# A change to a kernel

A Trainium2 kernel in raw Bass. Each change is traced through the code before it is run; then its result is given, and at the end why.

## The inputs

From the reference program:

~~~python
D_MODEL = 1024
BATCH = 1
SEQ = 256
DEPTH = 2
CHUNK = 64
Q_BLOCK = 128
ROPE_THETA = 500000.0
HEAD_DIM = 64
MLA_HEADS = 8
DIFF_HEADS = 4
FOX_HEADS = 4
D_MIX = (MLA_HEADS + DIFF_HEADS + FOX_HEADS) * HEAD_DIM
MLA_Q_RANK = 384
MLA_KV_RANK = 256
MLA_NOPE = 64
MLA_ROPE = 32
MLA_V = HEAD_DIM
DIFF_QK = HEAD_DIM // 2
DIFF_V = HEAD_DIM
DIFF_ROT = DIFF_QK // 4
DIFF_W = DIFF_HEADS * HEAD_DIM
FOX_W = FOX_HEADS * HEAD_DIM
IN_SPLITS = (MLA_Q_RANK, MLA_KV_RANK, MLA_ROPE,
             DIFF_W, DIFF_W, DIFF_W,
             FOX_W, FOX_W, FOX_W, FOX_HEADS)
IN_COLS = MLA_Q_RANK + MLA_KV_RANK + MLA_ROPE + 3 * DIFF_W + 3 * FOX_W + FOX_HEADS
N_EXPERTS = 16
N_GROUPS = 4
GROUP_SIZE = N_EXPERTS // N_GROUPS
TOP_K = 2
D_EXPERT = 512
DEEPNORM_ALPHA = (2 * DEPTH) ** 0.25
DEEPNORM_BETA = (8 * DEPTH) ** -0.25
LN_EPS = 1e-5
RMS_EPS = 1e-6
NEG_INF = -1e30
F32 = jnp.float32
D_FF = 2816
FFN_RESIDUAL = 0.5
SSD_HEADS = 16
SSD_HEAD_DIM = 64
SSD_GROUPS = 2
WINDOW = 128
def setup_inputs(seed=0):
    out = dict(first_inputs(seed))
    for name, value in second_inputs(seed + 1).items():
        if name != "x":
            out[name + "_2"] = value
    return out
def setup_inputs(seed=0):
    import zlib
    import numpy as np
    out = dict(_drawn_inputs(seed))
    spreads = {}
    factors = {'mla_q_norm_g': 8.0,
     'mla_kv_norm_g': 3.213,
     'diff_lam_k1': 3.323,
     'diff_subln_g': 2.715,
     'mem_norm_2': 7.332,
     'mem_knorm_2': 8.0,
     'ssd_conv_b_2': 3.858,
     'attn_bqkv_2': 4.569,
     'attn_qnorm_2': 7.84,
     'attn_knorm_2': 8.0,
     'attn_sinks_2': 18.825,
     'attn_bo_2': 4.142,
     'xattn_norm_2': 8.0,
     'xattn_qnorm_2': 8.0}
    for name, (base, spread) in spreads.items():
        noise = np.random.default_rng([zlib.crc32(name.encode()), seed]).standard_normal(out[name].shape)
        drawn = base * np.exp(spread * noise) if base else spread * noise
        out[name] = jnp.asarray(drawn.astype(out[name].dtype))
    for name, factor in factors.items():
        out[name] = (out[name] * factor).astype(out[name].dtype)
    return out
~~~

## The kernel

This version passes the check below. Parts that the changes do not touch are left out, as marked.

~~~python
# ... lines 1 to 5 stand in the diff
import concourse.bass as bass
from concourse import mybir
F32 = mybir.dt.float32
F32R = mybir.dt.float32r
I32 = mybir.dt.int32
ACT = mybir.ActivationFunctionType
ALU = mybir.AluOpType
AXX = mybir.AxisListType.X
D, T, DEPTH, HD = 1024, 256, 2, 64
F, NE, FE = 2816, 16, 512
CW = 2048
NS, NR = 3, 3
# ... lines 18 to 46 left out
    hi = (np.asarray(x, np.float32).view(np.uint32) & 0xFFFFF000).view(np.float32)
# ... lines 48 to 66 left out
        at, i = 64 * (h % 2) + 32 * (h // 2 % 2), h // 4
# ... lines 68 to 78 left out
    at, out = 0, {}
# ... lines 80 to 101 left out
    at = 0
# ... lines 103 to 108 left out
    return sum(c for _, c in ROWS[stage])
# ... lines 110 to 118 left out
def pack_moving(W, wide=512):
    K, N = W.shape
    return [W[k0 * 128:(k0 + n) * 128, n0:n0 + w].reshape(n, 128, w).transpose(1, 0, 2).reshape(-1)
            for n0, w, k0, n in plan_moving(K, N, wide)]
def pack_still(W):
    return W.reshape(2, 128, 4, 128).transpose(1, 2, 0, 3).reshape(-1)
def pack_pair(G, U, f):
    g = G[:, f * 128:(f + 1) * 128].reshape(-1, 128, 128).transpose(1, 0, 2)
    u = U[:, f * 128:(f + 1) * 128].reshape(-1, 128, 128).transpose(1, 0, 2)
    return np.stack([g, u], axis=1).reshape(-1)
def pack_down(W, f):
    return W[f * 128:(f + 2) * 128].reshape(2, 128, -1).transpose(1, 0, 2).reshape(-1)
def plan_gated(nf):
    out = []
    for f in range(0, nf, 2):
        out += [("gu", f), ("gu", f + 1)]
        if f >= 2:
# ... lines 136 to 142 stand in the diff
    x = np.concatenate([G[:, f * 128:(f + 2) * 128], U[:, f * 128:(f + 2) * 128]], axis=1)
    return x[half * 512:(half + 1) * 512].reshape(4, 128, 512).transpose(1, 0, 2).reshape(-1)
def pack_experts(G, U, W):
    nf = FE // 128
    return [pack_quad(G[f // nf], U[f // nf], f % nf - f % 2, f % 2) if kind == "gu" else pack_down(W[f // nf], f % nf)
            for kind, f in plan_experts()]
def sizes_moving(K, N, wide=512):
    return [w * n for _, w, _, n in plan_moving(K, N, wide)]
WZ = 352
STREAM = []
for _l in range(DEPTH):
# ... lines 154 to 158 left out
STREAM += [("mem_wkv", sizes_moving(D, 2 * D)), ("ffn10", [CW] * len(plan_gated(F // 128))),
# ... lines 160 to 168 left out
        at, cols = 0, {}
# ... lines 170 to 242 left out
Mark = namedtuple("Mark", "sem value")
# ... lines 244 to 249 left out
class Clerk:
# ... lines 251 to 257 left out
    def tick(self, *keys, sem=None, by=1):
        sem = sem or self.name
        self.n[sem] += by
        for key in keys:
            self.K.at[key] = Mark(sem, self.n[sem])
        return self.K.sem[sem], by
# ... lines 264 to 266 left out
    def need(self, *keys):
        out = []
        for key in keys:
            if key is None or self.dry:
                continue
            if isinstance(key, list):
                out += self.need(*key)
                continue
            sem, value = key if isinstance(key, Mark) else self.K.at[key]
            if value > self.seen.get(sem, 0):
                self.seen[sem] = value
                out.append((self.K.sem[sem], value))
        return out
    def end(self, stage):
        self.K.at["end", stage, self.name] = self.last
    def chunk(self, name):
        i = self.chunks
        assert self.K.chunks[i][0] == name, (self.K.chunks[i], name)
        self.chunks += 1
        return i
# ... lines 287 to 292 left out
        after = Counter(c.n)
# ... lines 294 to 334 left out
    for _ in steps:
        pass
def mixed(main, side, places):
    at = 0
# ... lines 339 to 350 left out
def placed(plan):
    steps, places = [], []
    for x in plan:
        if x is None:
            places.append(len(steps))
        else:
            steps.append(x)
    return steps, places
def bc(ap, axis, n):
    ap = ap.unsqueeze(axis)
    shape = list(ap.shape)
    shape[axis] = n
    return ap.broadcast_to(shape)
def r3(ap, b):
    return ap.rearrange("p (a b) -> p a b", b=b)
# ... lines 366 to 379 stand in the diff
        def sb(name, n, dt=F32):
            return ctx.enter_context(nc.sbuf_tensor(name, [128, n], dt))
        self.stage = [sb(f"stage{i}", CW // 2) for i in range(2 * NS)]
        self.hi = [sb(f"hi{i}", CW, F32R) for i in range(NR)]
        self.lo = [sb(f"lo{i}", CW, F32R) for i in range(NR)]
        self.thi = sb("thi", 8 * T, F32R)
        self.tlo = sb("tlo", 8 * T, F32R)
        self.ahi = sb("ahi", 4 * T, F32R)
        self.alo = sb("alo", 4 * T, F32R)
        self.X = sb("X", 2 * D)
# ... lines 390 to 400 left out
        self.bank = [ctx.enter_context(nc.psum_tensor(f"bank{i}", [128, 512], F32)) for i in range(8)]
        names = ("pe", "act", "dve", "pool", "hi", "lo", "used", *(f"ld{i}" for i in range(2 * NS)),
                 "d_const", "d_mask", "d_x", "d_x1", "d_rw", "d_row", "d_ln", "d_late", "d_out")
        self.sem = {n: ctx.enter_context(nc.semaphore("s_" + n)) for n in names}
        self.at = {}
        self.ident = self.c("ident")
        self.zto = self.c("zto")
        self.tri, self.ones = self.zto[:, 128:256], self.zto[:, 256:384]
# ... lines 409 to 429 left out
    def row(self, stage, name):
# ... lines 431 to 434 left out
    def room(self, at, n, count=None):
        if count is None:
            return self.scr[:, at:at + n]
        return [self.scr[:, at + i * n:at + (i + 1) * n] for i in range(count)]
    def round_room(self, at, n):
        return self.scr_r[:, at:at + n]
    def load(self, s, c, i):
        name, at, n = self.chunks[i]
        for p, (x, y) in enumerate(((0, n // 2), (n // 2, n))):
# ... lines 444 to 448 left out
            s.dma_start(self.stage[b][:, :y - x], src).then_inc(*c.tick(("ld", i, p), sem=f"ld{b}", by=16))
    def split_act(self, a, c):
        i = c.splits
        c.splits += 1
        if i >= len(self.chunks):
            return
        n = self.chunks[i][2]
        for p, (x, y) in enumerate(((0, n // 2), (n // 2, n))):
            for w in c.need(("ld", i, p), ("used", i - NR) if i >= NR else None):
                a.wait_ge(*w)
            a.activation(self.hi[i % NR][:, x:y], self.stage[(2 * i + p) % (2 * NS)][:, :y - x], ACT.Copy).then_inc(
                *c.tick(("hi", i, p), sem="hi"))
    def split_dve(self, v, c):
        i = c.splits
        c.splits += 1
        if i >= len(self.chunks):
            return
        n = self.chunks[i][2]
        for p, (x, y) in enumerate(((0, n // 2), (n // 2, n))):
            for w in c.need(("ld", i, p), ("hi", i, p), ("used", i - NR) if i >= NR else None):
                v.wait_ge(*w)
            v.tensor_tensor(self.lo[i % NR][:, x:y], self.stage[(2 * i + p) % (2 * NS)][:, :y - x],
                            self.hi[i % NR][:, x:y].bitcast(F32), ALU.subtract).then_inc(
                *c.tick(("lo", i, p), sem="lo"))
# ... lines 473 to 477 left out
    def moving_pe(self, t, c, S, name, Kd, N, ready, free, src=None, turned=False, pairs=PAIRS, wide=512, quarters=None,
                  part=slice(None)):
        thi, tlo = src or (self.thi, self.tlo)
        np_ = len(pairs)
        kt = Kd // 128
        plan = plan_moving(Kd, N, wide)[part]
        turn0 = plan[0][0] // wide
        for n0, w, k0, n in plan:
# ... lines 486 to 496 left out
            def products(js, tts):
                for j in js:
                    for tt in tts:
                        xs = slice((k0 + j) * T + tt * 128, (k0 + j) * T + tt * 128 + 128)
                        ws = slice(j * w, (j + 1) * w)
# ... lines 502 to 515 left out
                m.then_inc(*c.tick(("used", i), *([(S, name, "mm", turn, 1)] if full else []), sem="used"))
            elif early:
# ... lines 518 to 521 left out
                m.then_inc(*c.tick(("used", i), *([(S, name, "mm", turn, tt) for tt in range(2)] if full else []),
                                   sem="used"))
            elif full:
                products(range(n), [0]).then_inc(*c.tick((S, name, "mm", turn, 0)))
                products(range(n), [1]).then_inc(*c.tick(("used", i), (S, name, "mm", turn, 1), sem="used"))
            else:
                products(range(n), range(2)).then_inc(*c.tick(("used", i), sem="used"))
            yield
    def pair_pe(self, t, c, S, name, f, bank, ready, free, turned=False):
        i = c.chunk(name)
        hi, lo = self.hi[i % NR], self.lo[i % NR]
        for x in c.need(("hi", i, 1), ("lo", i, 1), free, None if turned else ready):
            t.wait_ge(*x)
        def part(s, ks):
            out = self.bank[bank][:, s * T:(s + 1) * T]
            for k in ks:
                ws = slice((s * 8 + k) * 128, (s * 8 + k + 1) * 128)
# ... lines 539 to 550 left out
        part(1, range(8)).then_inc(*c.tick(("used", i), (S, "prod", f), sem="used"))
    def quad_pe(self, t, c, S, name, f, ready, free):
        i = c.chunk(name)
        hi, lo = self.hi[i % NR], self.lo[i % NR]
        for x in c.need(("hi", i, 1), ("lo", i, 1), free if f % 2 == 0 else None, ready):
            t.wait_ge(*x)
        for j in range(2):
            for s in range(2):
                out = self.bank[4 + (f - f % 2 + j) % 4][:, s * T:(s + 1) * T]
                for kk in range(4):
                    k = 4 * (f % 2) + kk
                    ws = slice(kk * 512 + (2 * s + j) * 128, kk * 512 + (2 * s + j + 1) * 128)
# ... lines 563 to 566 left out
        m.then_inc(*c.tick(("used", i), *([(S, "prod", f - 1), (S, "prod", f)] if f % 2 else []), sem="used"))
    def turn_pe(self, t, c, S, tag, src, kts, ready, free, b0=4, strip=None):
# ... lines 569 to 579 left out
    def turn_act(self, a, c, S, tag, kts, scale=None, free=None, hi=None, b0=4):
        hi = self.thi if hi is None else hi
# ... lines 582 to 593 left out
    def turn_dve(self, v, c, S, tag, kts, scale=None, free=None, hi=None, lo=None, b0=4, part=slice(None)):
        hi = self.thi if hi is None else hi
        lo = self.tlo if lo is None else lo
# ... lines 597 to 612 left out
    def turned(S, tag, kts=8):
        return [(S, tag, "lo", n) for n in range((kts + 1) // 2)]
# ... lines 615 to 629 left out
        for tt in range(2):
# ... lines 631 to 633 left out
            g.tensor_tensor(st[:, 15:16], st[:, 14:15], self.c("half")[:, :1], ALU.pow).then_inc(*c.tick((S, "rstd", tt)))
    def ln_scaled(self, v, c, S, src):
        for tt in range(2):
# ... lines 637 to 649 left out
        for tt in range(2):
# ... lines 651 to 674 left out
        for tt in range(2):
            self.rms_act(a, c, S, ("n", tt), src[tt], 1, D, ready[tt], 64 + 8 * tt, junk)
    def rms_x_dve(self, v, c, S, src, out):
        for tt in range(2):
# ... lines 679 to 684 left out
        for tt in range(2):
# ... lines 686 to 701 left out
    def heads_act(self, a, c, S, tag, n, width, dst, banks, p0=0, free=None):
# ... lines 703 to 710 left out
    def heads_dve(self, v, c, S, tag, n, width, dst, banks, p0=0, free=None):
# ... lines 712 to 729 left out
    def strips_act(self, a, c, S, tag, dst, bank, free=None):
# ... lines 731 to 733 left out
    def strips_dve(self, v, c, S, tag, dst, bank, free=None):
        for w in c.need((S, tag, "tp"), free):
            v.wait_ge(*w)
        v.tensor_copy(dst[:, 0:2 * T], self.bank[bank][:, :]).then_inc(*c.tick((S, tag, "ev")))
# ... lines 738 to 747 left out
    def attention_pe(self, t, c, S, units, ready, free, sc, pt, lean=False, order=None):
# ... lines 749 to 792 left out
    def attention_dve(self, v, c, S, units, pt, st2=None, lean=False, order=None):
        for u, p in order or self.parts(len(units)):
            unit = units[u]
            H, nk = len(unit["heads"]), unit["nk"]
            per, nt, dv, scale = unit.get("per", 512 // nk), nk // 128, unit["dv"], unit["scale"]
            c0 = 96 + 80 * (u % 2)
            m, s, x, b = (self.st[:, c0 + 16 * i:c0 + 16 * i + H] for i in range(4))
            if p == 1:
# ... lines 801 to 808 left out
                if "shift" in unit:
                    v.scalar_tensor_tensor(m, m, scale, unit["shift"], ALU.mult, ALU.add).then_inc(*c.tick())
                    for w in c.need(c.last):
                        v.wait_ge(*w)
                    v.tensor_tensor(b, unit["shift"], m, ALU.subtract).then_inc(*c.tick((S, "bias", u)))
                elif "sink" in unit:
                    v.scalar_tensor_tensor(r3(m, H // 2), r3(m, H // 2), scale, unit["sink"], ALU.mult, ALU.max).then_inc(
# ... lines 816 to 818 left out
                    v.tensor_tensor(r3(x, H // 2), unit["sink"], r3(m, H // 2), ALU.subtract).then_inc(*c.tick())
                    v.tensor_scalar(b, m, -1.0, None, ALU.mult).then_inc(*c.tick((S, "bias", u)))
                else:
                    v.tensor_scalar(b, m, -scale, None, ALU.mult).then_inc(*c.tick((S, "bias", u)))
# ... lines 823 to 839 left out
            elif p == 4:
                hp = 512 // dv
                for i in range((H + hp - 1) // hp):
# ... lines 843 to 847 left out
                    if "lam" in unit:
# ... lines 849 to 852 left out
                        v.tensor_tensor(r3(unit["out"], dv), o8[:, 0:hb:2, :], o8[:, 1:hb:2, :], ALU.subtract).then_inc(
# ... lines 854 to 861 left out
    def attention_act(self, a, c, S, units, sc, pt, order=None):
        for u, p in order or self.parts(len(units)):
            unit = units[u]
            H, nk, scale = len(unit["heads"]), unit["nk"], unit["scale"]
# ... lines 866 to 877 left out
            elif p == 3:
                for w in c.need((S, "pT", u, 0), (S, "o", u - 2) if u > 1 else None):
                    a.wait_ge(*w)
                a.activation(pt[u % 2][:, 0:512], self.bank[4][:, :], ACT.Copy).then_inc(*c.tick((S, "pt", u, 0)))
            yield
    def gated_pe(self, t, c, S, name, plan, ready, turned, free4, free0, aside=None, quad=False):
        nf = max(f for k, f in plan if k == "gu") + 1
        for kind, f in plan:
            if kind == "gu" and quad:
                self.quad_pe(t, c, S, name, f, ready if f == 0 else None,
                             [(S, "out", f - 4), (S, "out", f - 3)] if f >= 4 else [free4[f, 4 + f], free4[f + 1, 5 + f]]
                             if f % 2 == 0 else None)
                continue
            if kind == "gu":
                self.pair_pe(t, c, S, name, f, 4 + f % 4, ready if f == 0 else None,
                             (S, "out", f - 4) if f >= 4 and (f, 4 + f % 4) not in free4 else free4[f, 4 + f % 4],
                             turned and f == 0)
                if aside:
                    aside(f)
                continue
            i = c.chunk(name)
            hi, lo = self.hi[i % NR], self.lo[i % NR]
            for w in c.need(("hi", i, 1), ("lo", i, 1), [(S, "alo", f + j) for j in range(2)],
                            free0 if f == 0 else None):
                t.wait_ge(*w)
            last = f + 2 == nf
            for tt in range(2):
                for j, half in [(j, h) for h in range(2) for j in range(2)] if last else [(j, h) for j in range(2) for h in range(2)]:
                    at = ((f + j) % 4) * T + tt * 128
                    xs = slice(at, at + 128)
                    ws = slice(j * D + half * 512, j * D + half * 512 + 512)
                    out = self.bank[tt * 2 + half][:, :]
                    t.matmul(out, self.ahi[:, xs], hi[:, ws], start=(f + j == 0), stop=False)
                    t.matmul(out, self.ahi[:, xs], lo[:, ws], start=False, stop=False)
                    m = t.matmul(out, self.alo[:, xs], hi[:, ws], start=False, stop=(f + j == nf - 1))
                    if last and j == 1 and (tt, half) != (1, 1):
# ... lines 914 to 934 stand in the diff
                                (S, "alo", f - 4) if f >= 4 else None):
                    a.wait_ge(*w)
                a.activation(self.ahi[:, sl], val[f % 4], ACT.Copy).then_inc(*c.tick((S, "ahi", f)))
            if aside:
                aside(f)
    def gated_pool(self, g, c, S, plan, at, gate, aside=None):
        sil = self.room(at, T, 4)
        for kind, f in plan:
            if kind == "gu":
                for w in c.need((S, "sil", f)):
                    g.wait_ge(*w)
# ... lines 946 to 981 stand in the diff
            self.split_dve(v, c)
        if not full:
            return
        for tt in range(2):
            x = self.x(tt)[:, n0:n0 + w]
            for y in c.need((S, name, "mm", turn, tt), c.last):
                v.wait_ge(*y)
            v.tensor_tensor(x, x, self.bank[PAIRS[turn % 2][tt]][:, :w], ALU.add).then_inc(
                *c.tick((S, name, "ev", turn, tt), (S, "x", tt), (S, "y", tt, turn)))
            if bias is not None:
# ... lines 992 to 994 left out
    def add_act(self, a, c, name):
        for _ in self.pieces(c, name, D, D):
            self.split_act(a, c)
# ... lines 998 to 1001 left out
        for tt in range(2):
# ... lines 1003 to 1013 left out
    def rstd(self, tt):
        return self.st[:, 65 + 8 * tt:66 + 8 * tt]
# ... lines 1016 to 1018 left out
    def rms_turn_dve(self, v, c, S, before, gain, at):
        xn = self.room(at, D, 2)
        for tt in range(2):
# ... lines 1022 to 1024 left out
            v.tensor_scalar(xn[tt], self.x(tt), self.rstd(tt), None, ALU.mult).then_inc(*c.tick((S, "xn", tt)))
# ... lines 1026 to 1029 left out
    def turn_rows_pe(self, t, c, S, tag, src, ready, free):
        for tt in range(2):
            for n in range(4):
# ... lines 1033 to 1037 left out
                m.then_inc(*c.tick((S, tag, "tp", n)))
    def raw_turn_pe(self, t, c, S, before, free):
        for n in range(4):
# ... lines 1041 to 1046 left out
            m.then_inc(*c.tick((S, "n", "tp", n)))
    def raw_turn_act(self, a, c, S, before, gain, junk):
        self.turn_act(a, c, S, "n", 8, scale=gain)
        self.half_squares_act(a, c, S, before, junk)
    def raw_turn_dve(self, v, c, S, gain):
        self.turn_dve(v, c, S, "n", 8, scale=gain)
        for tt in range(2):
            self.half_means_dve(v, c, S, tt)
    def begin_act(self, a, c):
        for _ in range(NR - 1):
# ... lines 1057 to 1059 left out
        xs = self.mixer_rooms()["y"]
        for tt in range(2):
# ... lines 1062 to 1076 left out
        at = q_at + 4096
        proj = self.room(0, IN_COLS, 2)
        R = {"proj": proj, "q": self.room(q_at, 768, 2),
             "v": self.room(q_at + 3072, 512, 2), "att": self.room(at, 1024, 4),
             "qT": self.room(at + 4096, 8 * T), "kT": self.room(at + 6144, 8 * T),
             "fqT": self.room(at + 8192, 2 * T), "fkT": self.room(at + 9216, 2 * T), "y": self.room(at + 8192, D, 2)}
# ... lines 1083 to 1092 left out
    def mixer_units(self, l, S):
        R = self.mixer_rooms()
# ... lines 1095 to 1097 left out
        def unit(tt, heads, out, m, kT_, qT_, place, **kw):
# ... lines 1099 to 1130 left out
            kind = {"banked": paired} if "lam" in kw else {"banked": forgetting} if "shift" in kw else {"scores": scores}
# ... lines 1132 to 1136 left out
        for tt, hs in ((0, range(8)), (1, range(4)), (1, range(4, 8))):
            units.append(unit(tt, list(hs), R["o_diff"], 128, kT, qT,
                              lambda h: (32 * (h // 2), 32 * (h // 2) + 32, h % 2 * T), scale=32 ** -0.5, lam=self.lam[:, 2:3],
                              ready=[(S, "dq", "ev"), (S, "dk", "ev")],
                              v=vals(lambda k: col(k, "dv"), hs[0] // 2, 2)))
        for tt in (0, 1):
            units.append(unit(tt, list(range(4)), R["o_fox"], 384, fkT, fqT,
                              lambda h: (64 * (h // 2), 64 * (h // 2) + 64, h % 2 * T), per=2, scale=0.125, shift=cum[tt],
                              ready=[(S, "fq", "ev"), (S, "fk", "ev"), (S, "cum"), (S, "lb")],
                              v=vals(lambda k: col(k, "fv"), 0)))
        for tt, hs in ((0, range(8)), (1, range(4)), (1, range(4, 8))):
            units.append(unit(tt, list(hs), R["o_mla"], 128, kT, qT, lambda h: (0, 96, h * T), scale=96 ** -0.5,
                              ready=[self.heads(S, "hq", 8), *[(S, "hk", "ev", n) for n in range(6)]],
# ... lines 1150 to 1158 left out
        for tt in range(2):
            self.rms_act(a, c, S, ("dn", tt), o[tt], 4, 64, (S, "o", 2), 80 + 8 * tt, self.gb_[:, 1088:1152])
    def diff_means_dve(self, v, c, S):
        for tt in range(2):
            self.rms_dve(v, c, S, ("dn", tt), 4, 64, 1e-6, 80 + 8 * tt)
    def diff_pow(self, g, c, S):
        for tt in range(2):
# ... lines 1166 to 1168 left out
        for tt in range(2):
# ... lines 1170 to 1179 left out
        hi, lo = self.hi[i % NR], self.lo[i % NR]
# ... lines 1181 to 1194 left out
        S, (before, ln, src) = f"mix{l}", self.before_mixer(l)
        R = self.mixer_rooms()
# ... lines 1197 to 1199 left out
        ev = lambda name, turn: [(S, name, "ev", turn, tt) for tt in range(2)]
# ... lines 1201 to 1204 left out
        for i, _ in enumerate(self.moving_pe(t, c, S, wi_a, D, 1024, x, [(None, None)] * 2, turned=True)):
# ... lines 1206 to 1259 left out
        for tt in range(2):
# ... lines 1261 to 1267 left out
        for tt in range(2):
# ... lines 1269 to 1272 left out
        S, (before, ln, src) = f"mix{l}", self.before_mixer(l)
        R = self.mixer_rooms()
# ... lines 1275 to 1306 left out
        for i, _ in enumerate(proj_in(wi_a, 1024, 0)):
# ... lines 1308 to 1384 left out
        for _ in self.pieces(c, wo_a, 512, D):
            self.split_act(a, c)
        y = R["y"]
        for half in range(2):
# ... lines 1389 to 1413 left out
        for tt in range(2):
# ... lines 1415 to 1445 left out
        S, (before, ln, src) = f"mix{l}", self.before_mixer(l)
        R = self.mixer_rooms()
        proj, q, vv, qT, kT, y = (R[n] for n in ("proj", "q", "v", "qT", "kT", "y"))
        col = lambda tt, i: self.col(proj, tt, i)
        row = lambda n: self.row("mla", n)
# ... lines 1451 to 1486 left out
        for i, _ in enumerate(proj_in(wi_a, 1024, 0)):
# ... lines 1488 to 1579 left out
            v.tensor_copy(vv[1], self.bank[7][:, :]).then_inc(*c.tick((S, ukv, "ev", 0, 1)))
# ... lines 1581 to 1601 left out
        for turn, n0, w, full in self.pieces(c, wo_a, 512, D):
# ... lines 1603 to 1621 left out
        S = f"mix{l}"
        R = self.mixer_rooms()
        for i, at in ((0, 64), (1, 72)):
# ... lines 1625 to 1642 left out
        S, R = f"moe{l}", self.moe_rooms(l)
# ... lines 1644 to 1650 left out
        S, R = f"moe{l}", self.moe_rooms(l)
# ... lines 1652 to 1657 left out
        S, R = f"moe{l}", self.moe_rooms(l)
# ... lines 1659 to 1664 left out
        S, M = f"moe{l}", f"mix{l}"
# ... lines 1666 to 1677 left out
        S, R = f"moe{l}", self.moe_rooms(l)
# ... lines 1679 to 1686 left out
        S, R, M = f"moe{l}", self.moe_rooms(l), f"mix{l}"
# ... lines 1688 to 1696 left out
        R = {"es": self.room(0, 2048), "xT": self.room(2048, 8 * T), "mm": self.room(4096, D, 2)}
# ... lines 1698 to 1716 left out
        last = l == DEPTH - 1
# ... lines 1718 to 1721 left out
        S, R = f"moe{l}", self.moe_rooms(l)
# ... lines 1723 to 1735 left out
        S, R = f"moe{l}", self.moe_rooms(l)
# ... lines 1737 to 1740 left out
        for tt in range(2):
# ... lines 1742 to 1766 left out
        S, R = f"moe{l}", self.moe_rooms(l)
# ... lines 1768 to 1792 left out
        S, R = f"moe{l}", self.moe_rooms(l)
# ... lines 1794 to 1809 left out
        for tt in range(2):
# ... lines 1811 to 1833 left out
        for tt in range(2):
# ... lines 1835 to 1873 left out
        for tt in range(2):
# ... lines 1875 to 1879 left out
        for turn, n0, w, full in self.pieces(c, "mem_wkv", D, 2 * D, part=slice(2, None)):
# ... lines 1881 to 1893 left out
        S, R = f"moe{l}", self.moe_rooms(l)
# ... lines 1895 to 1905 left out
        S, R = f"moe{l}", self.moe_rooms(l)
# ... lines 1907 to 1936 left out
        S, R = f"moe{l}", self.moe_rooms(l)
# ... lines 1938 to 1940 left out
        for tt in range(2):
# ... lines 1942 to 1958 left out
        S, R = f"moe{l}", self.moe_rooms(l)
# ... lines 1960 to 1965 left out
        S, R = f"moe{l}", self.moe_rooms(l)
# ... lines 1967 to 2000 left out
    def compact_pe(self, t, c, l):
# ... lines 2002 to 2004 left out
        def turn(p):
            for w in c.need((V, "val", p), (V, "alo", p - 2) if p > 1 else (V, "back", p)):
                t.wait_ge(*w)
            for j in range(2):
                m = t.transpose(self.bank[6 + p % 2][:, j * C:(j + 1) * C], R["val"][p % 2][:, j * C:(j + 1) * C], self.ident)
            m.then_inc(*c.tick((V, "tp", p)))
# ... lines 2011 to 2028 left out
        for kind, f in plan_experts():
# ... lines 2030 to 2032 left out
            if kind == "d":
# ... lines 2034 to 2041 left out
                for j in range(2):
                    xs = slice((p % 4) * T + j * C, (p % 4) * T + (j + 1) * C)
                    for half in range(2):
                        ws = slice(j * D + half * 512, j * D + half * 512 + 512)
# ... lines 2046 to 2055 left out
            for kk in range(4):
# ... lines 2057 to 2059 left out
                xs, ws = slice(k * 512 + g * C, k * 512 + (g + 1) * C), slice(kk * 512, (kk + 1) * 512)
# ... lines 2061 to 2097 left out
    def mem_first_act(self, a, c, V, R):
        self.turn_act(a, c, V, "mm", 8, scale="mem_norm")
        for turn, n0, w, full in self.pieces(c, "mem_wkv", D, 2 * D, part=slice(0, 2)):
            self.split_act(a, c)
            for tt in range(2) if full else ():
                for x in c.need((V, "mem_wkv", "mm", 0, tt)):
                    a.wait_ge(*x)
                a.activation(R["mk"][tt][:, 0:w], self.bank[tt][:, :w], ACT.Copy).then_inc(*c.tick((V, "mem_wkv", "ev", 0, tt)))
    def compact_act(self, a, c, l):
        S, R = f"moe{l}", self.moe_rooms(l)
        V, C, nf = (S, "compact"), 128, FE // 128 * 4
        def turn(p):
            for w in c.need((V, "tp", p), (V, "down", p - 4) if p > 3 else None, (V, "alo", p - 4) if p > 3 else None):
                a.wait_ge(*w)
            a.activation(self.ahi[:, (p % 4) * T:(p % 4 + 1) * T], self.bank[6 + p % 2][:, 0:T],
                         ACT.Copy).then_inc(*c.tick((V, "ahi", p)))
        def collect(g):
            for half in range(2):
# ... lines 2116 to 2118 left out
                a.activation(R["sent"][g][0][:, half * 512:half * 512 + 512], self.bank[2 * (g % 2) + half][:, :],
                             ACT.Copy).then_inc(*c.tick((V, "yhi", g, half)))
        for k in range(8):
            for w in c.need((V, "fetch", k)):
                a.wait_ge(*w)
            a.activation(R["ghi"][:, k * 512:(k + 1) * 512], self.bank[k][:, :], ACT.Copy).then_inc(*c.tick((V, "xhi", k)))
        for kind, f in plan_experts():
# ... lines 2126 to 2133 left out
            if f % 2:
                for w in c.need((V, "prod", p), (V, "val", p - 2) if p > 1 else None):
                    a.wait_ge(*w)
                a.activation(R["sil"][p % 2], self.bank[4 + p % 2][:, 0:T], ACT.Silu).then_inc(*c.tick((V, "sil", p)))
# ... lines 2138 to 2145 left out
    def compact_dve(self, v, c, l):
        S, R = f"moe{l}", self.moe_rooms(l)
        V, C, nf = (S, "compact"), 128, FE // 128 * 4
        def turn(p):
            for w in c.need((V, "ahi", p)):
                v.wait_ge(*w)
            sl = slice((p % 4) * T, (p % 4 + 1) * T)
            v.tensor_tensor(self.alo[:, sl], self.bank[6 + p % 2][:, 0:T], self.ahi[:, sl].bitcast(F32),
                            ALU.subtract).then_inc(*c.tick((V, "alo", p)))
        def collect(g):
            for half in range(2):
                sl = slice(half * 512, half * 512 + 512)
                for w in c.need((V, "yhi", g, half)):
                    v.wait_ge(*w)
                v.tensor_tensor(R["sent"][g][1][:, sl], self.bank[2 * (g % 2) + half][:, :], R["sent"][g][0][:, sl].bitcast(F32),
                                ALU.subtract).then_inc(*c.tick((V, "ylo", g, half)))
        def send(g, tt):
            for half in range(2):
                bk = self.bank[2 * (g % 2) + half]
                sl = slice(half * 512, half * 512 + 512)
# ... lines 2166 to 2170 left out
                else:
                    v.tensor_tensor(R["y"][tt][:, sl], R["y"][tt][:, sl], bk[:, :], ALU.add).then_inc(
                        *c.tick((V, "sent", g, tt, half)))
        for k in range(8):
            sl = slice(k * 512, (k + 1) * 512)
            for w in c.need((V, "xhi", k)):
                v.wait_ge(*w)
            v.tensor_tensor(R["glo"][:, sl], self.bank[k][:, :], R["ghi"][:, sl].bitcast(F32), ALU.subtract).then_inc(
# ... lines 2179 to 2182 left out
        for kind, f in plan_experts():
# ... lines 2184 to 2195 left out
            if f % 2:
                for w in c.need((V, "sil", p), (V, "tp", p - 2) if p > 1 else (V, "gc")):
                    v.wait_ge(*w)
                v.scalar_tensor_tensor(R["val"][p % 2], R["sil"][p % 2], R["gc"][:, f // 4:f // 4 + 1],
                                       self.bank[4 + p % 2][:, T:2 * T], ALU.mult, ALU.mult).then_inc(*c.tick((V, "val", p)))
# ... lines 2201 to 2215 left out
        for tt in range(2):
            if l == DEPTH - 1:
                self.turn_dve(v, c, V, "mm", 8, scale="mem_norm", part=slice(3 * tt, 3 * tt + 3 - 2 * tt))
# ... lines 2219 to 2223 left out
            self.ln_scaled(v, c, V, R["y"])
            return
        pieces = self.pieces(c, "mem_wkv", D, 2 * D, part=slice(0, 2))
        next(pieces)
        self.split_dve(v, c)
        self.ln_scaled(v, c, V, R["y"])
        next(pieces)
        self.split_dve(v, c)
    FFN = {"ffn10": ("ffn1_norm0", "moe1"), "ffn20": ("ffn2_norm0", "cross0"),
           "ffn11": ("ffn1_norm1", "ffn20"), "ffn21": ("ffn2_norm1", "cross1")}
    def freed(self, S):
# ... lines 2235 to 2241 stand in the diff
        w = {"cross0": "xwo0", "cross1": "xwo1", "ssd": "out_ssd"}[S]
        return [(S, w, "ev", b // 2, b % 2) for b in range(4)] + self.turned(S, "o")
    def ffn_pe(self, t, c, S):
        gain, before = self.FFN[S]
        free = self.freed(before)
        plan = plan_gated(F // 128)
# ... lines 2248 to 2293 stand in the diff
        plan = plan_gated(F // 128)
# ... lines 2295 to 2318 stand in the diff
                for w in c.need((S, "sum", tt, half)):
                    v.wait_ge(*w)
                v.scalar_tensor_tensor(x, self.bank[tt * 2 + half][:, :], 0.5, x, ALU.mult, ALU.add).then_inc(
                    *c.tick((S, "y", tt, half), (S, "x", tt)))
        c.end(S)
    def ffn_pool(self, g, c, S):
        if S == "ffn10":
            for tt in range(2):
                self.rms_pool(g, c, S, ("mk", tt), 4, 96 + 32 * tt)
        else:
            self.rms_x_pool(g, c, S)
        c.end(S)
    def head_scaled(self, v, c, S, tag, x, H, w, gain, col, rows, *done):
# ... lines 2332 to 2337 left out
        v.tensor_tensor(r3(x, w), r3(x, w), bc(gain, 1, H), ALU.mult).then_inc(*c.tick(*done))
# ... lines 2339 to 2345 left out
    def cross_pe(self, t, c, l):
        S, before, wq, wo = f"cross{l}", ("ssd", "swa")[l], f"xwq{l}", f"xwo{l}"
# ... lines 2348 to 2376 left out
        for tt in range(2):
            for h in range(4):
# ... lines 2379 to 2385 left out
                m.then_inc(*c.tick((S, "o", "tp", h)))
        for _ in self.moving_pe(t, c, S, wo, D, D, self.turned(S, "o"), [[(S, "exp", 0)] * 2, [(S, "exp", 1)] * 2],
                                turned=True):
            pass
        c.end(S)
    def cross_act(self, a, c, l):
        S, before, wq, wo = f"cross{l}", ("ssd", "swa")[l], f"xwq{l}", f"xwo{l}"
        q, qT, P, pt = self.cross_rooms()
        junk = self.room(2 * D, D)
# ... lines 2395 to 2399 left out
        def heads(n):
            for w in c.need((S, ("h", n), "tp", 0)):
                a.wait_ge(*w)
            for i in range(2):
                a.activation(qT[:, (4 * n + i) * T:(4 * n + i + 1) * T], self.bank[4 + 2 * n][:, i * T:(i + 1) * T], ACT.Copy,
                             scale=self.vec(f"xqn{l}", i)).then_inc(*c.tick((S, ("h", n), "ev", 0)))
        for i, (turn, n0, w, full) in enumerate(self.pieces(c, wq, D, D)):
            self.split_act(a, c)
            if full:
                for tt in range(2):
                    for x in c.need((S, wq, "mm", turn, tt), (S, ("n", tt), "r")):
                        a.wait_ge(*x)
                    a.activation(q[tt][:, n0:n0 + w], self.bank[PAIRS[turn % 2][tt]][:, :w], ACT.Copy,
                                 scale=self.rstd(tt)).then_inc(
# ... lines 2414 to 2429 left out
        for tt in range(2):
            for w in c.need((S, "pT", tt, 0)):
                a.wait_ge(*w)
            a.activation(pt[tt][:, 0:512], self.bank[4 + 2 * tt][:, :], ACT.Copy).then_inc(*c.tick((S, "pt", tt, 0)))
# ... lines 2434 to 2436 left out
    def cross_dve(self, v, c, l):
        S, before, wq, wo = f"cross{l}", ("ssd", "swa")[l], f"xwq{l}", f"xwo{l}"
# ... lines 2439 to 3291 left out
def program(nc, d, out):
    with ExitStack() as ctx:
        K = Kernel(nc, ctx, d)
# ... lines 3295 to 3328 left out
~~~

## The check

Each version is built for the chip and then run in the instruction-level simulator with its race detector on. The run must end, and the outputs must be finite and agree with the reference within bounds. A version can fail by a data race, a semaphore race, a deadlock, NaN or inf, wrong values, a read of memory that it has not written, or a refusal by the build. The simulator fills memory that was never written with NaN and refuses most reads of bytes that still belong to an earlier tile.

## Change 1, to the kernel above

~~~diff
--- before.py
+++ after.py
@@ -1,5 +1,4 @@
 from collections import Counter, namedtuple
-from dataclasses import dataclass
 from contextlib import ExitStack
 import math
 import numpy as np
@@ -136,7 +135,8 @@
             out.append(("d", f - 2))
     return out + [("d", nf - 2)]
 def pack_gated(G, U, W):
-    return [pack_pair(G, U, f) if kind == "gu" else pack_down(W, f) for kind, f in plan_gated(G.shape[1] // 128)]
+    return [pack_quad(G, U, f - f % 2, f % 2) if kind == "gu" else pack_down(W, f)
+            for kind, f in plan_gated(G.shape[1] // 128)]
 def plan_experts():
     return plan_gated(NE * FE // 128)
 def pack_quad(G, U, f, half):
@@ -366,14 +366,6 @@
 def even_odd(ap, w):
     return ap.rearrange("p (s b d) -> p b s d", b=2, d=w)
 PAIRS = [(0, 1), (2, 3)]
-@dataclass
-class Factor:
-    row: object
-    diag: list
-    junk: object
-    strips: list
-    def out(self, f):
-        return self.strips[f % 4]
 class Kernel:
     def __init__(self, nc, ctx, d):
         self.nc, self.d = nc, d
@@ -914,21 +906,21 @@
                         m.then_inc(*c.tick((S, "sum", tt, half)))
             m.then_inc(*c.tick(("used", i), (S, "down", f), (S, "sum", 1, 1), sem="used"))
     @staticmethod
-    def strips_then(f, quad, factor):
+    def strips_then(f, quad):
         if quad:
             return [f - 1, f] if f % 2 else []
-        return {0: [], 1: [], 2: [0, 1], 3: [2, 3]}.get(f, [f]) if factor else [f]
-    def gated_act(self, a, c, S, name, plan, at, gate=False, aside=None, quad=False, factor=None):
+        return [f]
+    def gated_act(self, a, c, S, name, plan, at, gate=False, aside=None, quad=False):
         sil, val = self.room(at, T, 4), self.room(at + 4 * T, T, 4)
         for kind, f in plan:
             c.chunk(name)
             self.split_act(a, c)
             if kind == "d":
                 continue
-            for f in self.strips_then(f, quad, factor):
-                gate_in = factor.out(f)[:, :T] if factor else self.bank[4 + f % 4][:, :T]
+            for f in self.strips_then(f, quad):
+                gate_in = self.bank[4 + f % 4][:, :T]
                 sl = slice((f % 4) * T, (f % 4 + 1) * T)
-                for w in c.need((S, "out", f) if factor else (S, "prod", f), (S, "val", f - 4) if f >= 4 else None):
+                for w in c.need((S, "prod", f), (S, "val", f - 4) if f >= 4 else None):
                     a.wait_ge(*w)
                 a.activation(sil[f % 4], gate_in, ACT.Silu).then_inc(*c.tick((S, "sil", f)))
                 for w in c.need((S, "val", f), (S, "down", f - 4 - f % 2) if f >= 4 else None,
@@ -946,36 +938,141 @@
                 g.tensor_tensor(sil[f % 4], sil[f % 4], gate(f), ALU.mult).then_inc(*c.tick((S, "gate", f)))
                 if aside:
                     aside(f)
-    def gated_dve(self, v, c, S, name, plan, at, gate=False, aside=None, quad=False, factor=None):
+    def gated_dve(self, v, c, S, name, plan, at, gate=False, aside=None, quad=False):
         sil, val = self.room(at, T, 4), self.room(at + 4 * T, T, 4)
         for kind, f in plan:
             c.chunk(name)
             self.split_dve(v, c)
             if kind == "d":
                 continue
-            for f in self.strips_then(f, quad, factor):
+            for f in self.strips_then(f, quad):
                 up = self.bank[4 + f % 4][:, T:]
                 sl = slice((f % 4) * T, (f % 4 + 1) * T)
-                if factor:
-                    if f == 0:
-                        for w in c.need((S, "across")):
-                            v.wait_ge(*w)
-                        v.tensor_copy(factor.row, self.bank[0][:, :T]).then_inc(*c.tick((S, "row")))
-                    for w in c.need((S, "prod", f), (S, "row"), (S, "sil", f - 4) if f >= 4 else None):
-                        v.wait_ge(*w)
-                    v.tensor_tensor(r3(factor.out(f), T), r3(self.bank[4 + f % 4][:, :], T), bc(factor.row, 1, 2),
-                                    ALU.mult).then_inc(*c.tick((S, "out", f)))
-                    up = factor.out(f)[:, T:]
                 for w in c.need((S, "gate" if gate else "sil", f), (S, "ahi", f - 4) if f >= 4 else None):
                     v.wait_ge(*w)
                 v.tensor_tensor(val[f % 4], sil[f % 4], up, ALU.mult).then_inc(
-                    *c.tick((S, "val", f), *(() if factor else ((S, "out", f),))))
+                    *c.tick((S, "val", f), (S, "out", f)))
                 for w in c.need((S, "ahi", f), (S, "down", f - 4 - f % 2) if f >= 4 else None, c.last):
                     v.wait_ge(*w)
                 v.tensor_tensor(self.alo[:, sl], val[f % 4], self.ahi[:, sl].bitcast(F32), ALU.subtract).then_inc(
                     *c.tick((S, "alo", f)))
             if aside:
                 aside(f)
+    def wide_rooms(self, at):
+        return self.room(at, T, 2), [self.room(at + (2 + 2 * q) * T, T, 2) for q in range(2)]
+    def wide_bank(self, p, tt):
+        return self.bank[(4 + 2 * (p % 2) if p else 0) + tt]
+    def wide_pe(self, t, c, S, plan, at, ready, free, held, aside=None):
+        _, val = self.wide_rooms(at)
+        last = max(f for k, f in plan if k == "gu") // 2
+        def turn(p):
+            bank = 4 + 2 * (p % 2)
+            for w in c.need((S, "val", p, 0), (S, "val", p, 1), held(p, 6)):
+                t.wait_ge(*w)
+            for j in range(2):
+                for tt in range(2):
+                    m = t.transpose(self.bank[bank][:, j * T + tt * 128:j * T + tt * 128 + 128],
+                                    val[p % 2][tt][:, j * 128:(j + 1) * 128], self.ident)
+            m.then_inc(*c.tick((S, "tp", p)))
+        for kind, f in plan:
+            p = f // 2
+            i = c.chunk(S)
+            hi, lo = self.hi[i % NR], self.lo[i % NR]
+            for w in c.need(("hi", i, 1), ("lo", i, 1)):
+                t.wait_ge(*w)
+            if kind == "gu":
+                if f % 2 == 0:
+                    for w in c.need([(S, "alo", p - 2), (S, "val", p - 2, 1)] if p > 1 else None, held(p, 4), free if p == 0 else None):
+                        t.wait_ge(*w)
+                for kk in range(4):
+                    k = 4 * (f % 2) + kk
+                    ws = slice(kk * 512, (kk + 1) * 512)
+                    for w in c.need(ready[k // 2]):
+                        t.wait_ge(*w)
+                    for tt in range(2):
+                        xs = slice(k * T + tt * 128, k * T + tt * 128 + 128)
+                        out = self.wide_bank(p, tt)[:, :]
+                        t.matmul(out, self.thi[:, xs], hi[:, ws], start=(k == 0), stop=False)
+                        t.matmul(out, self.thi[:, xs], lo[:, ws], start=False, stop=False)
+                        m = t.matmul(out, self.tlo[:, xs], hi[:, ws], start=False, stop=(k == 7))
+                        if k == 7 and tt == 0:
+                            m.then_inc(*c.tick((S, "prod", p, 0)))
+                m.then_inc(*c.tick(("used", i), *([(S, "prod", p, 1)] if f % 2 else []), sem="used"))
+                if f % 2 == 0 and p:
+                    turn(p - 1)
+                continue
+            for w in c.need((S, "alo", p), (S, "val", 0, 1) if p == 0 else None):
+                t.wait_ge(*w)
+            for tt in range(2):
+                for j, half in [(j, h) for h in range(2) for j in range(2)] if p == last else \
+                        [(j, h) for j in range(2) for h in range(2)]:
+                    xs = slice(((f + j) % 4) * T + tt * 128, ((f + j) % 4) * T + tt * 128 + 128)
+                    ws = slice(j * D + half * 512, j * D + half * 512 + 512)
+                    out = self.bank[tt * 2 + half][:, :]
+                    t.matmul(out, self.ahi[:, xs], hi[:, ws], start=(f + j == 0), stop=False)
+                    t.matmul(out, self.ahi[:, xs], lo[:, ws], start=False, stop=False)
+                    m = t.matmul(out, self.alo[:, xs], hi[:, ws], start=False, stop=(p == last and j == 1))
+                    if p == last and j == 1 and (tt, half) != (1, 1):
+                        m.then_inc(*c.tick((S, "sum", tt, half)))
+                if p == last - 1 and tt == 0:
+                    turn(last)
+            m.then_inc(*c.tick(("used", i), (S, "down", p), (S, "sum", 1, 1), sem="used"))
+            if aside:
+                aside(p)
+    def wide_act(self, a, c, S, plan, at, scaled=True, aside=None):
+        sil, _ = self.wide_rooms(at)
+        last = max(f for k, f in plan if k == "gu") // 2
+        def turn(p):
+            sl = slice((p % 2) * 512, (p % 2) * 512 + 512)
+            for w in c.need((S, "tp", p), [(S, "down", p - 2), (S, "alo", p - 2)] if p > 1 else None):
+                a.wait_ge(*w)
+            a.activation(self.ahi[:, sl], self.bank[4 + 2 * (p % 2)][:, :], ACT.Copy).then_inc(*c.tick((S, "ahi", p)))
+        for kind, f in plan:
+            p = f // 2
+            c.chunk(S)
+            self.split_act(a, c)
+            if kind == "gu" and f % 2:
+                for tt in range(2):
+                    for w in c.need((S, "prod", p, tt), (S, "val", p - 1, tt) if p else None,
+                                    (S, ("n", tt), "r") if scaled else None):
+                        a.wait_ge(*w)
+                    a.activation(sil[tt], self.wide_bank(p, tt)[:, 0:T], ACT.Silu,
+                                 scale=self.rstd(tt) if scaled else 1.0).then_inc(*c.tick((S, "sil", p, tt)))
+            elif kind == "gu" and p:
+                turn(p - 1)
+            elif kind == "d" and p == last - 1:
+                turn(last)
+            if aside:
+                aside(kind, f)
+    def wide_dve(self, v, c, S, plan, at, scaled=True, aside=None):
+        sil, val = self.wide_rooms(at)
+        last = max(f for k, f in plan if k == "gu") // 2
+        def turn(p):
+            sl = slice((p % 2) * 512, (p % 2) * 512 + 512)
+            for w in c.need((S, "ahi", p), (S, "down", p - 2) if p > 1 else None):
+                v.wait_ge(*w)
+            v.tensor_tensor(self.alo[:, sl], self.bank[4 + 2 * (p % 2)][:, :], self.ahi[:, sl].bitcast(F32),
+                            ALU.subtract).then_inc(*c.tick((S, "alo", p)))
+        for kind, f in plan:
+            p = f // 2
+            c.chunk(S)
+            self.split_dve(v, c)
+            if kind == "gu" and f % 2:
+                for tt in range(2):
+                    up = self.wide_bank(p, tt)[:, T:]
+                    for w in c.need((S, "sil", p, tt), (S, "tp", p - 2) if p > 1 else None):
+                        v.wait_ge(*w)
+                    if scaled:
+                        v.scalar_tensor_tensor(val[p % 2][tt], up, self.rstd(tt), sil[tt], ALU.mult, ALU.mult).then_inc(
+                            *c.tick((S, "val", p, tt)))
+                    else:
+                        v.tensor_tensor(val[p % 2][tt], sil[tt], up, ALU.mult).then_inc(*c.tick((S, "val", p, tt)))
+            elif kind == "gu" and p:
+                turn(p - 1)
+            elif kind == "d" and p == last - 1:
+                turn(last)
+            if aside:
+                aside(kind, f)
     def add_dve(self, v, c, S, name, pair_turn, bias=None, split=True):
         turn, n0, w, full = pair_turn
         if split:
@@ -2235,7 +2332,7 @@
         if S == "moe1":
             return [(S, "mem_wkv", "ev", 2 + b // 2, b % 2) for b in range(4)] + [joined(S)] * 4
         if S.startswith("ffn"):
-            return [(S, "y", b // 2, b % 2) for b in range(4)] + [(S, "val", f) for f in (20, 21, 18, 19)]
+            return [(S, "y", b // 2, b % 2) for b in range(4)] + [(S, "alo", 10), (S, "val", 10, 1), (S, "alo", 9), (S, "val", 9, 1)]
         if S == "swa":
             return [(S, "wo_2", "ev", b // 2, b % 2) for b in range(4)] + [(S, "pt", 5, 0), (S, "pt", 5, 1)] + \
                 self.turned(S, "o2", 4)
@@ -2248,46 +2345,33 @@
         if S == "ffn10":
             R = self.moe_rooms(1)
             self.turn_pe(t, c, S, "n", lambda tt: R["xn"][tt], 8, self.normed(S), free[4:])
-            def aside(f):
-                if f == 3:
+            def aside(p):
+                if p == 0:
                     self.heads_pe(t, c, S, "mk", lambda tt, i: R["mk"][tt][:, i * 128:(i + 1) * 128], 8, 128,
-                                  (S, "mkn"), (4, 5, 6, 7), [(S, "val", f) for f in range(4)])
-            free4 = {(4 + m, 4 + m): (S, "mk", "ev", m) for m in range(4)}
+                                  (S, "mkn"), (4, 5, 6, 7), [(S, "alo", 0), (S, "val", 0, 1), (S, "val", 1, 0), (S, "val", 1, 1)])
+            mk = {(2, 4): [(S, "mk", "ev", 0), (S, "mk", "ev", 1)], (1, 6): (S, "mk", "ev", 2), (3, 4): (S, "mk", "ev", 3)}
+            self.wide_pe(t, c, S, plan, R["ffn"], self.turned(S, "n"), free[0:4], lambda p, b: mk.get((p, b)), aside)
         else:
-            R = self.factor()
             self.raw_turn_pe(t, c, S, before, free[4:])
-            def aside(f):
-                if f == 1:
-                    for tt in range(2):
-                        for w in c.need((S, "diag", tt), free[0]):
-                            t.wait_ge(*w)
-                        m = t.matmul(self.bank[0][:, tt * 128:(tt + 1) * 128], self.ones, R.diag[tt], start=True, stop=True)
-                    m.then_inc(*c.tick((S, "across")))
-            free4 = {}
-        free4.update({(f, 4 + f): (S, "n", "lo", f) for f in range(4)})
-        self.gated_pe(t, c, S, S, plan, self.turned(S, "n"), True, free4,
-                     free[0:4] + [None if S == "ffn10" else (S, "row")], aside)
+            self.wide_pe(t, c, S, plan, 3 * D, self.turned(S, "n"), free[0:4], lambda p, b: None)
         c.end(S)
-    def factor(self):
-        return Factor(self.room(0, T), self.room(T, 128, 2), self.room(2 * T, 512), self.room(1024, 2 * T, 4))
     def ffn_act(self, a, c, S):
         gain, before = self.FFN[S]
         plan = plan_gated(F // 128)
         if S == "ffn10":
             R = self.moe_rooms(1)
             self.turn_act(a, c, S, "n", 8, scale=gain)
-            def aside(f):
-                if f == 0:
+            def aside(kind, f):
+                if (kind, f) == ("gu", 0):
                     for tt in range(2):
                         self.rms_act(a, c, S, ("mk", tt), R["mk"][tt], 4, 256,
                                      [("moe1", "mem_wkv", "ev", n, tt) for n in range(2)], 96 + 32 * tt, self.memk[:, 0:D])
-                if f == 3:
+                if (kind, f) == ("d", 0):
                     self.heads_act(a, c, S, "mk", 8, 128, self.memk, (4, 5, 6, 7))
-            self.gated_act(a, c, S, S, plan, R["ffn"], aside=aside)
+            self.wide_act(a, c, S, plan, R["ffn"], False, aside)
         else:
-            R = self.factor()
-            self.raw_turn_act(a, c, S, before, gain, R.junk)
-            self.gated_act(a, c, S, S, plan, 3 * D, factor=R)
+            self.raw_turn_act(a, c, S, before, gain, self.room(2 * T, 512))
+            self.wide_act(a, c, S, plan, 3 * D)
         c.end(S)
     def ffn_dve(self, v, c, S):
         gain, before = self.FFN[S]
@@ -2295,24 +2379,19 @@
         if S == "ffn10":
             R = self.moe_rooms(1)
             self.turn_dve(v, c, S, "n", 8, scale=gain)
-            def aside(f):
-                if f == 0:
+            def aside(kind, f):
+                if (kind, f) == ("gu", 0):
                     for tt in range(2):
                         self.rms_dve(v, c, S, ("mk", tt), 4, 256, 1e-6, 96 + 32 * tt)
                     for tt in range(2):
                         self.head_scaled(v, c, S, ("mk", tt), R["mk"][tt], 4, 256, self.row("mem", "kn"), 96 + 32 * tt,
                                          "row_mem", (S, "mkn"))
-                if f == 3:
+                if (kind, f) == ("d", 0):
                     self.heads_dve(v, c, S, "mk", 8, 128, self.memk, (4, 5, 6, 7))
-            self.gated_dve(v, c, S, S, plan, R["ffn"], aside=aside)
+            self.wide_dve(v, c, S, plan, R["ffn"], False, aside)
         else:
-            R = self.factor()
             self.raw_turn_dve(v, c, S, gain)
-            for tt in range(2):
-                for w in c.need((S, ("n", tt), "r")):
-                    v.wait_ge(*w)
-                v.tensor_scalar(R.diag[tt], self.ident, self.rstd(tt), None, ALU.mult).then_inc(*c.tick((S, "diag", tt)))
-            self.gated_dve(v, c, S, S, plan, 3 * D, factor=R)
+            self.wide_dve(v, c, S, plan, 3 * D)
         for tt in range(2):
             for half in range(2):
                 x = self.x(tt)[:, half * 512:half * 512 + 512]
~~~

### Trace

1. The hunks in order.
- The `dataclass` import and `Factor` go.
- `pack_gated`: "gu" chunks now use `pack_quad(G, U, f - f % 2, f % 2)`.
- `strips_then`, `gated_act` and `gated_dve` lose the factor path.
- New `wide_rooms`, `wide_bank`, `wide_pe`, `wide_act` and `wide_dve` touch, among others, banks 0-7, thi/tlo, ahi/alo, six T-wide scratch strips and the sems pe, act, dve and used.
- `freed` for ffn names alo 10, val 10/1, alo 9, val 9/1 for banks 4-7.
- `ffn_pe`, `ffn_act` and `ffn_dve` call the wide routines. The diag, across and row steps go, and the mk asides move.

2. Packing. `pack_quad` puts 256 gate columns and then 256 up columns of four 128-row blocks in one chunk, 4*512 = 2048 = CW, the size STREAM gives. `wide_pe` reads `kk * 512:(kk + 1) * 512` with `k = 4 * (f % 2) + kk`, so f=0 covers k 0..3 and f=1 covers k 4..7. The output is [128 tokens, 512]: gate in 0:T, up in T:. `wide_act` reads 0:T and `wide_dve` reads T:. For f=20,21 the columns run 2560..2815, inside 2816. The layout agrees.

3. Arithmetic. The raw turn scales features by the gain only. `wide_act` computes Silu(rstd*g) with a [128,1] scale, where partitions are now tokens. `wide_dve` computes (up*rstd)*sil. That is silu(g)*u on normalised input. ffn10 turns `R["xn"]` and uses `scaled=False`. The [P,1] scale is a legal operand form, and the DVE instruction has one PSUM tensor input (`up`), which keeps the one-PSUM-input rule of the Trainium skill (PSUM). The matmul operands stay thi/tlo stationary and hi/lo moving, 512 wide, one bank.

4. Plan: gu0 gu1 gu2 gu3 d0 gu4 gu5 d2 ... gu20 gu21 d18 d20; last = 10. Product banks: p=0 in 0,1; p=1 in 6,7; p=2 in 4,5; p=10 in 4,5. `turn(p)` goes to bank 4 for even p and bank 6 for odd p.

5. First trips. p=0 waits `free` (banks 0-3) and each `ready[k // 2]`; after k=7 all four "lo" marks are seen, so banks 4-7 of the "n" turn have been read. gu2 may then write 6,7. `turn(0)` writes bank 4 after val 0,0 and 0,1. Does d0, with `start=(f + j == 0)`, overwrite banks 0,1 while they are read? It waits `(S, "alo", p), (S, "val", 0, 1)`; val 0 follows sil 0. Closed. Each of the four banks gets start at j=0, once.

6. Middle trip, p=4, banks 4,5. Before gu8: `(S, "alo", 2)` covers bank 4, since alo 2 is the last reader of turn 2 (it waits ahi 2), and `(S, "val", 2, 1)` covers bank 5. After gu8 comes `turn(3)` into bank 6, whose product was read by val 3,0. The half-finished group of p=4 lies in 4,5, so no start flag of a transpose clears its bits. prod 4,0 fires after the last matmul into bank 4; the following matmuls write bank 5. ACT reading bank 4 does not meet PE there. DVE reads bank 4 only after sil 4,0, while ACT may be in bank 5. No shared bank.

7. Last trip. d18 is p=9: `turn(last)` comes after tt=0, writes bank 4 and waits val 10,0 and 10,1, made at gu21. ACT and DVE run `turn(last)` at p == last-1. d20 waits alo 10. The tail orders (half, j), so each of the first three banks ticks "sum" at its final j=1 and (1,1) ticks with "used". `ffn_dve` finds all four.

8. SBUF reuse. ahi slot `(p % 2) * 512` equals `((2p) % 4) * T`, and the bank layout `j * T + tt * 128` matches `xs`. Overwriting ahi waits down p-2 and alo p-2; alo waits down p-2; val waits tp p-2; sil waits val p-1,tt. For p=0 and 1 the old readers of ahi/alo are earlier PE matmuls and, for ahi, the DVE subtractions that those matmuls had awaited. ACT waits tp 0 or tp 1, later PE instructions, and TensorE matmuls complete in program order by the Trainium skill (TensorE). Is there a same-engine read-after-write without a wait? DVE alo reads ahi and PSUM only, and ACT never reads its own output. None.

9. Does rstd stay valid? It is now read until p=10. It is written before the "r" mark, which ACT awaits, and DVE follows through sil. The next stage's statistics need the new x, which follows sum, alo 10, tp 10 and val 10. Ordered through printed waits, as far as those statistics read x; their bodies are left out.

10. Is there a cycle through the weight ring? With begin splitting NR-1 = 2 chunks, step i splits chunk i+2 and needs used i-1. ACT step 2: split 4 needs used 1, then tp 0. PE needs chunk 2 (split at step 0) and val 0 (step 1). ACT step 5: split 7 needs used 4 (d0), which needs alo 0 from step 2. The d18 step: its split needs used of gu21, which is earlier on PE; `turn(10)` sits inside d18 and needs val 10 only. No engine waits for something behind its own wait.

11. The mk asides. PE runs `heads_pe` after d0 into 4-7, with frees alo 0 (bank 4), val 0,1 (bank 5, whose older "n" read is already seen), val 1,0 (6) and val 1,1 (7). DVE reaches val 1 at gu3, before `heads_dve` at d0. mkn comes from gu0. Afterwards gu4 waits `(2, 4)` = ev 0,1; `turn(1)` waits `(1, 6)` = ev 2, and its val 1 inputs sit in SBUF; gu6 waits `(3, 4)` = ev 3 and alo 1. Each bank has its evacuation awaited. `held(p, 6)` elsewhere gives None, which `need` skips; lists are flattened. No hole. The `heads_*` bodies are left out; the four ev keys are the ones the old `free4` used.

12. `freed` and rooms. Bank 4 is last read by alo 10, 5 by val 10,1, 6 by alo 9, 7 by val 9,1, in list order, and every key is ticked. In the raw stages the sil and val strips are 3072..4607 against 3072..5119 before, and the junk room keeps 512..1023, so it overlaps no new strip. A later writer of the val strips must follow tp 10; x's update implies that. A left-out line that still names `(ffn, "val", f)`, `factor=` or `self.factor()` would fail, but none is printed.

13. Forecast. No printed line yields a fault. The riskiest new access is the transpose of val into the bank that held its own product, next to the following pair's open accumulation. It is closed by `c.need((S, "val", p, 0), (S, "val", p, 1), held(p, 6))` and by the alternation of banks. The remaining doubt is stale key names in left-out stages and the order of scratch reuse there. The version should pass.

Verdict before the run: it passes the check (chance of passing: 87 in 100).

### Result

The version passed the check. It also gave the right result on a Trainium2 chip.

## Why change 1 passed

A near version failed with a data race:

~~~text
PsumBankConflict: PSUM bank conflict (core 0): PE WRITE(bank5) and the earlier Activation READ(bank5) both use PSUM bank 5, partitions 0-31, and nothing orders them: the earlier instruction is Activation instruction #869 and engine PE is only synchronized with Activation instructions through #867.
Prior Instruction I-33002 : ACT Activation out=[dt.float32r@thi_set+768:[[2048, 128], [1, 256]]] in=[dt.float32@bank5_set+256:[[512, 128], [1, 256]], 0, dt.float32@vecs_sb_set+11:[[216, 128], [1, 1]], 0] func=ActivationFunctionType.Copy  update:S[s_act]++1
[cut]
~~~

From that version to this one:

~~~diff
--- before.py
+++ after.py
@@ -961,4 +961,6 @@
     def wide_rooms(self, at):
         return self.room(at, T, 2), [self.room(at + (2 + 2 * q) * T, T, 2) for q in range(2)]
+    def wide_bank(self, p, tt):
+        return self.bank[(4 + 2 * (p % 2) if p else 0) + tt]
     def wide_pe(self, t, c, S, plan, at, ready, free, held, aside=None):
         _, val = self.wide_rooms(at)
@@ -981,5 +983,5 @@
             if kind == "gu":
                 if f % 2 == 0:
-                    for w in c.need([(S, "alo", p - 2), (S, "val", p - 2, 1)] if p > 1 else None, held(p, 4)):
+                    for w in c.need([(S, "alo", p - 2), (S, "val", p - 2, 1)] if p > 1 else None, held(p, 4), free if p == 0 else None):
                         t.wait_ge(*w)
                 for kk in range(4):
@@ -990,5 +992,5 @@
                     for tt in range(2):
                         xs = slice(k * T + tt * 128, k * T + tt * 128 + 128)
-                        out = self.bank[4 + 2 * (p % 2) + tt][:, :]
+                        out = self.wide_bank(p, tt)[:, :]
                         t.matmul(out, self.thi[:, xs], hi[:, ws], start=(k == 0), stop=False)
                         t.matmul(out, self.thi[:, xs], lo[:, ws], start=False, stop=False)
@@ -1000,5 +1002,5 @@
                     turn(p - 1)
                 continue
-            for w in c.need((S, "alo", p), free if p == 0 else None):
+            for w in c.need((S, "alo", p), (S, "val", 0, 1) if p == 0 else None):
                 t.wait_ge(*w)
             for tt in range(2):
@@ -1035,5 +1037,5 @@
                                     (S, ("n", tt), "r") if scaled else None):
                         a.wait_ge(*w)
-                    a.activation(sil[tt], self.bank[4 + 2 * (p % 2) + tt][:, 0:T], ACT.Silu,
+                    a.activation(sil[tt], self.wide_bank(p, tt)[:, 0:T], ACT.Silu,
                                  scale=self.rstd(tt) if scaled else 1.0).then_inc(*c.tick((S, "sil", p, tt)))
             elif kind == "gu" and p:
@@ -1058,5 +1060,5 @@
             if kind == "gu" and f % 2:
                 for tt in range(2):
-                    up = self.bank[4 + 2 * (p % 2) + tt][:, T:]
+                    up = self.wide_bank(p, tt)[:, T:]
                     for w in c.need((S, "sil", p, tt), (S, "tp", p - 2) if p > 1 else None):
                         v.wait_ge(*w)
~~~

The place most easily broken is the first product, p=0. The "n" turn fills banks 4-7, and ACT and DVE read them chunk by chunk. `wide_pe` waits only `ready[k // 2]` before each block, so at k=0 only the first "lo" mark is certain. The line that keeps this right is `return self.bank[(4 + 2 * (p % 2) if p else 0) + tt]`: pair 0 goes to banks 0 and 1, guarded by `free if p == 0 else None`. By the time gu2 and `turn(0)` touch banks 6, 7 and 4, the waits for k up to 7 have passed all four "lo" marks.

The near version used `self.bank[4 + 2 * (p % 2) + tt]`, so pair 0, tt=1 wrote bank 5 when only mark 0 had been awaited. The message shows exactly this: PE WRITE(bank5) against an ACT Copy that reads bank5 at +256 and writes `thi_set+768`, block 3 of the turn, with PE synchronized with ACT only through #867 and the read at #869. The rule comes from the message, and the Trainium skill's PSUM page agrees: two engines on one bank and quadrant must be ordered.

Moving pair 0 to banks 0,1 puts it where "down" accumulates, so d0 must also come after val 0,1. The key `(S, "val", 0, 1) if p == 0 else None` states this, but `turn(0)` has already waited for val 0,1 on PE before d0, so `need` adds no wait for it.

The trace in hindsight. Step 5 decided it: pair 0 in banks 0,1 behind `free`, then banks 4-7 only after four "lo" marks, and d0 behind val 0,1. The result settles the doubts of steps 9 and 12 about left-out stages, for the simulator and for the reported chip run.
Step 13 calls the transpose beside the open accumulation "the riskiest new access"; the near run failed elsewhere, at pair 0's write against the turn's readers, which step 5 had already closed.
Step 3 is wrong that the operands of this product "stay thi/tlo stationary and hi/lo moving". `pair_pe` takes 128-wide weight slices and fills T-wide outputs with features on the partitions, which makes the weights stationary there (its matmul lines are left out). `wide_pe` swaps the two roles, which is why the partitions are now tokens; the swap is legal and does not change the verdict.
Step 10 took "With begin splitting NR-1 = 2 chunks" from `for _ in range(NR - 1):`, whose body is left out. Steps 9, 11 and 12 leaned on left-out bodies and said so.

To carry over. When a product starts while an earlier transpose's PSUM banks are still being evacuated and readiness is awaited block by block, check that every bank it writes under the first waits is one whose readers those waits already cover.
